# A change to a kernel

A Trainium2 kernel in raw Bass. Each change is traced through the code before it is run; then its result is given, and at the end why.

## The inputs

From the reference program:

~~~python
D_MODEL = 1024
BATCH = 1
SEQ = 512
DEPTH = 2
CHUNK = 64
SB_HEADS = 4
SB_HEAD_DIM = 64
SB_BLOCK = 128
GDN_HEADS = 4
GDN_HEAD_DIM = 128
GDN_CONV = 4
SC_WIDTH = 256
SC_CONV = 3
D_FF = 2816
PLE_DIM = 256
LN_EPS = 1e-5
NORM_EPS = 1e-6
ALPHA = (2 * DEPTH) ** 0.25
BETA = (8 * DEPTH) ** -0.25
SB_WIDTH = SB_HEADS * SB_HEAD_DIM
GDN_WIDTH = GDN_HEADS * GDN_HEAD_DIM
MIX_WIDTH = SB_WIDTH + GDN_WIDTH + SC_WIDTH
OFF_SB = 3 * SB_WIDTH
OFF_GDN_QKV = OFF_SB + 3 * GDN_WIDTH
OFF_GDN_Z = OFF_GDN_QKV + GDN_WIDTH
OFF_GDN_A = OFF_GDN_Z + GDN_HEADS
OFF_GDN_B = OFF_GDN_A + GDN_HEADS
IN_COLS = OFF_GDN_B + 3 * SC_WIDTH
HEAD_DIM = 128
N_MEM_TOK = 256
MEM_HEADS = 4
MEM_W = MEM_HEADS * HEAD_DIM
A_GROUPS = ((128, 1), (512, 4), (2048, 16))
N_A_GROUPS = len(A_GROUPS)
A_HEADS = 8
A_W = A_HEADS * HEAD_DIM
B_Q_HEADS = 8
B_KV_HEADS = 2
B_GROUP = B_Q_HEADS // B_KV_HEADS
B_W = B_Q_HEADS * HEAD_DIM
B_KV_W = B_KV_HEADS * HEAD_DIM
MIX_W = A_W
BRANCH_W = MIX_W + MEM_W
def setup_inputs(seed=0):
    out = dict(first_inputs(seed))
    for name, value in second_inputs(seed + 1).items():
        if name != "x":
            out[name + "_2"] = value
    return out
def setup_inputs(seed=0):
    import zlib
    import numpy as np
    out = dict(_drawn_inputs(seed))
    spreads = {}
    factors = {'gdn_norm_w': 8.0,
     'ple_b_gate': 8.0,
     'norm_g_2': 8.0,
     'mem_norm_g_2': 8.0,
     'mem_qn_g_2': 8.0,
     'mem_kn_g_2': 8.0,
     'qn_a_2': 8.0,
     'kn_a_2': 8.0,
     'qn_b_2': 8.0,
     'kn_b_2': 8.0}
    for name, (base, spread) in spreads.items():
        noise = np.random.default_rng([zlib.crc32(name.encode()), seed]).standard_normal(out[name].shape)
        drawn = base * np.exp(spread * noise) if base else spread * noise
        out[name] = __import__('jax').numpy.asarray(drawn.astype(out[name].dtype))
    for name, factor in factors.items():
        out[name] = (out[name] * factor).astype(out[name].dtype)
    return out
~~~

## The kernel

This version passes the check below. Parts that the changes do not touch are left out, as marked.

~~~python
from collections import namedtuple
from contextlib import ExitStack, contextmanager
import numpy as np
import concourse.bass as bass
from concourse import mybir
P = 128
S = 512
D = 1024
DC = D // P
DEPTH = 2
FF = 2816
FFC = FF // P
# ... lines 13 to 17 left out
NT = S // P
# ... lines 19 to 51 left out
LEVELS = 7
N_MAT = M_LEVEL + LEVELS
STEPS = LEVELS * NT
# ... lines 55 to 85 left out
BASE = unit_bases()
def build(nc, T):
    g = Chip()
    with ExitStack() as ctx:
# ... lines 90 to 101 left out
        g.XH, _ = place("x_hi", (P, DC, S), F32R)
        g.XL, _ = place("x_lo", (P, DC, S), F32R)
        g.T, squares = place("T", (P, 7, S), F32)
        g.SQ, _ = place("square_parts", (P, 2, S), F32R, squares)
        g.vec, _ = place("vec", (P, N_VEC), F32)
# ... lines 107 to 114 left out
        def over(name, shape, dt, kib):
            t, off = place(name, shape, dt, arena + kib * 1024)
            assert off + int(np.prod(shape[1:])) * (2 if dt == BF16 else 4) <= end, name
            return t
        g.CV = over("conv_qkv", (P, 12, S), F32, 0)
        g.PR = over("proj_rest", (P, 16, S), F32, 24)
# ... lines 121 to 123 left out
        g.SP = over("sb_softplus", (P, 2, 1280), F32, 72)
        g.M = over("delta_m", (P, 4, S), F32, 32)
        g.E = over("delta_e", (P, 4, S), F32, 40)
        g.DD = over("delta_d", (P, 4, 2 * P), F32, 52)
        g.XS = over("delta_x", (P, 2, 2, P), F32, 56)
        g.EA = over("delta_ea", (P, 2, 2 * P), F32, 58)
        g.C = over("delta_c", (P, 2, S), F32, 60)
# ... lines 131 to 138 stand in the diff
        g.PH = over("ple_hi", (P, 2, S), F32R, 4)
        g.PL = over("ple_lo", (P, 2, S), F32R, 8)
        g.PP = over("ple_proj", (P, 2, S), F32, 12)
        g.VV = over("v_tok", (P, 3, 4, S), F32, 0)
        g.QR = over("qk", (P, 2, 6, S), F32, 24)
        g.O = over("o", (P, 12, S), F32, 48)
        g.MASK = over("masks", (P, NT, 768), BF16, 72)
# ... lines 146 to 162 left out
        g.ps = ctx.enter_context(nc.psum_tensor("ps", [P, 8, S], F32))
        g.flat = g.ps[:, :, :].rearrange("p b n -> p (b n)")
        names = """x_landed const_landed arena_landed ple_landed mem_landed mem_stored hi_ready lo_ready unit_done consts_done
            silu_done gated_done hhi_done hlo_done y_done ylate_done late_mm ysum_done sq_done sqsum_done stat_done
            var_done std_done centre_done norm_done x_done xhi_done xlo_done mean_sq rsq_done rsum_done xsum_done mem_sq mem_sum mem_stat mem_std mem_rms dve_link act_link out_landed
            ph_done pl_done sig_done proj_evac cvs_done z_done
            sbvt_done sbv_copied z_mm zs_done ln_done sp_done suf_done arg_done att_done sbo_done
# ... lines 170 to 176 stand in the diff
        g.s = namedtuple("Semaphores", names)(*(ctx.enter_context(nc.semaphore(n)) for n in names))
        g.raw_landed = [ctx.enter_context(nc.semaphore(f"raw_landed{i}")) for i in range(RING)]
        block = ctx.enter_context(nc.Block())
        block.sync(lambda sp: sync_program(nc, sp, g, T))
        block.gpsimd(lambda pool: pool_program(nc, pool, g, T))
        block.scalar(lambda act: act_program(nc, act, g, T))
# ... lines 183 to 249 left out
def between(ops):
    out, held = [], []
    for op in ops:
        if isinstance(op, Sum):
            held.append(op)
        elif isinstance(op, Unit):
# ... lines 256 to 278 left out
def square_cols(r, width):
    return slice(r % 2 * N_MEM, r % 2 * N_MEM + N_MEM) if width == N_MEM else slice(0, width)
def normed(g, r):
    if r in range(R_MEM[0], R_MEM[0] + 8) or r in range(R_MEM[1], R_MEM[1] + 8):
        t = r % 8
        return g.MK[:, t, :] if t < 4 else g.MQ[:, t - 4, :]
    if r < R_MEM[1]:
        return g.QR[:, (r - R_A) // 6 % 2, (r - R_A) % 6, :]
    return g.BK[:, r - R_B, :] if r < R_B + 2 else g.BQ[:, r - R_B - 2, :]
V_SB, V_CONV, V_SC, V_Z = 1, 7, 19, 25
# ... lines 289 to 295 stand in the diff
    return v % 4 if v < SB_START else 3 + (v - SB_START) % 3
def sb_head(v, lag):
    h, rest = divmod(v - SB_START - lag, SB_STEP)
    return h if rest == 0 and 0 <= h < HEADS else None
def sb_out(g, t):
    return g.T[:, (6, 0)[t], :]
# ... lines 302 to 311 left out
HALVES = (slice(0, HALF), slice(HALF, S))
# ... lines 313 to 315 left out
def early(n):
    return DC - len(late(n))
EARLY_AT = [sum(early(m) for m in range(n)) for n in range(9)]
# ... lines 319 to 322 left out
def y_early(n, j):
    return EARLY_AT[n] + j + 1
# ... lines 325 to 367 left out
def sync_program(nc, sp, g, T):
    s = g.s
    w = T["weights"]
    def load(k, u, wait):
        src = w[u, :, :]
        if wait is not None:
            sp.wait_ge(s.lo_ready, wait)
# ... lines 375 to 379 left out
    sp.dma_start(g.vec[:, :], T["vecs"]).then_inc(s.const_landed, 16)
    sp.dma_start(g.mat[:, :, :], T["mats"]).then_inc(s.const_landed, 16)
    sp.dma_start(g.MEM[:, :, :], T["mem_t"]).then_inc(s.mem_landed, 16)
    with sp.Fori(1, N_UNITS // RING) as i:
        for k in range(RING):
            src = w[bass.ds(sp.snap(i * RING + k), 1), :, :].rearrange("a p n -> p (a n)")
            sp.wait_ge(s.lo_ready, i * RING + (k - RING + 1))
# ... lines 387 to 389 left out
    for j in range(DC):
        sp.wait_ge(s.y_done, Y_TAIL + 8 + j + 1)
        sp.dma_start(T["out"][:, j, :], g.Y[:, j, :]).then_inc(s.out_landed, 16)
    sp.wait_ge(s.out_landed, 16 * DC)
def pool_program(nc, pool, g, T):
    s = g.s
    def low(k, ready):
        pool.wait_ge(s.hi_ready, ready)
        for part in (slice(0, UNIT // 2), slice(UNIT // 2, UNIT)):
            ins = pool.tensor_tensor(g.wl[:, k, part], g.raw[:, k, part], g.wh[:, k, part], ALU.subtract)
        ins.then_inc(s.lo_ready, 1)
# ... lines 401 to 412 left out
    def square_low(r, width):
        cols = square_cols(r, width)
        pool.wait_ge(s.sqhi_done, parts(r))
        pool.tensor_tensor(g.SQ[:, 0, cols], g.T[:, 0, cols], g.SQ[:, 1, cols], ALU.subtract).then_inc(s.sqlo_done, 1)
    at = 0
    for m in range(DEPTH):
        for n in range(NT):
# ... lines 420 to 424 left out
            pool.tensor_tensor(q, q, g.EG[:, n, :].rearrange("p (h q) -> p h q", h=4), ALU.mult)\
                .then_inc(s.qdec_done, 1)
# ... lines 427 to 437 left out
def act_program(nc, act, g, T):
    s, ps, flat = g.s, g.ps, g.flat
    link = Link(act, s.act_link)
    fn = nc.scalar.activation
    eps_ffn, eps_ln, eps_rms, one = (g.small[:, 15, k:k + 1] for k in range(4))
    def vec(name, k, n=1):
        return g.vec[:, VEC[name][0] + k:VEC[name][0] + k + n]
    def log_exp_tables():
        act.preload_act_table_set("natural_log_exp_and_others")
    def hi(u0, i=0):
# ... lines 448 to 451 left out
        if u0 >= RING:
            act.wait_ge(s.unit_done, i * RING + (u0 - RING + 1))
        fn(g.wh[:, k, :], g.raw[:, k, :], ACT.Copy).then_inc(s.hi_ready, 1)
# ... lines 455 to 464 left out
    def square(n, j, half=None):
        cols = slice(0, S) if half is None else HALVES[half]
        if j >= 2:
            act.wait_ge(s.sqsum_done, summed(n, j - 2))
        if half is None:
            act.wait_ge(s.y_done, y_early(n, j))
        else:
            act.wait_ge(s.ylate_done, y_late(n, half, j))
        fn(g.T[:, 2 + j % 2, cols], g.Y[:, j, cols], ACT.Square).then_inc(s.sq_done, 1)
    def inv_sqrt(out, src, scale, eps, sem):
        link(fn(out, src, ACT.Ln, scale=scale, bias=eps))
        fn(out, out, ACT.Exp, scale=-0.5).then_inc(sem, 1)
    def mean_square(n, half):
        act.wait_ge(s.stat_done, stat(n, half, 1))
        total, _ = norm_bank(g, n, half)
        fn(g.T[:, 0, HALVES[half]], total, ACT.Square, scale=1.0 / D).then_inc(s.mean_sq, 1)
# ... lines 481 to 486 left out
        fn(rstd, log, ACT.Exp, scale=-0.5).then_inc(s.std_done, 1)
# ... lines 488 to 491 left out
        link(fn(log, total, ACT.Ln, scale=1.0 / D, bias=eps_rms))
        fn(rstd, log, ACT.Exp, scale=-0.5).then_inc(s.std_done, 1)
    def norm(n, eps, units, gates=None, middle=None):
        if n == 0:
            act.wait_ge(s.const_landed, 32)
            fn(g.ones[:, :], g.mat[:, M_ONES, :], ACT.Copy).then_inc(s.ones_done, 1)
# ... lines 498 to 513 left out
        for half in range(2):
            cols = HALVES[half]
            for j in range(DC):
                z, shift = norm_slot(g, n, j), vec("ln_b", 8 * n + j)
                act.wait_ge(s.norm_done, by_half(n, half, j))
                if n == 7:
                    if j >= 5:
                        act.wait_ge(s.rsum_done, rsum(0, half, j - 5))
                    fn(rms_square(g, 0, half, j), z, ACT.Square, bias=shift).then_inc(s.rsq_done, 1)
                else:
                    fn(g.XH[:, j, cols], z, ACT.Identity, bias=shift).then_inc(s.xhi_done, 1)
# ... lines 525 to 546 left out
    def x_square(j):
        act.wait_ge(s.y_done, Y_TAIL + j + 1)
# ... lines 549 to 552 left out
        fn(rms_square(g, 1, 0, j), g.Y[:, j, :], ACT.Square).then_inc(s.rsq_done, 1)
    def ffn(c, n):
        u0, v0 = BASE[f"in{c}"], BASE[f"out{c}"]
        act.preload_act_table(ACT.Silu)
        def pair(i):
            for k in range(2):
                act.wait_ge(s.unit_done, i * 4 + (u0 + 2 * k + 1))
# ... lines 560 to 582 left out
        if c == 3:
            for j in range(DC):
                act.wait_ge(s.sort_in, j + 1)
                fn(g.Y[:, j, :], g.T[:, 4 + j % 2, :], ACT.Copy).then_inc(s.sort_out, 1)
# ... lines 587 to 598 left out
        def arena():
            act.wait_ge(s.unit_done, v0 + FFC)
# ... lines 601 to 606 left out
    def mix_hi(m, k, chunk, src):
        fn(g.XH[:, chunk, :], src, ACT.Copy).then_inc(s.mixhi_done, 1)
    def mixer(m):
        u0 = BASE[f"mix{m}"]
        for v in range(29):
            if v == 28:
                act.preload_act_table(ACT.Silu)
                act.wait_ge(s.unit_done, u0 + 29)
            for t in qk_tiles(v):
                if t >= 3:
                    act.wait_ge(s.qkn_done, 8 * m + t - 2)
                fn(g.T[:, 4 + t % 3, :], g.CV[:, t, :], ACT.Square).then_inc(s.qksq_done, 1)
# ... lines 619 to 627 left out
            if V_DECAY <= v < V_DECAY + NT:
                n = v - V_DECAY
                act.wait_ge(s.gb_mm, 4 * m + n + 1)
                fn(g.EG[:, n, :], ps[:, 0, :], ACT.Exp).then_inc(s.eg_done, 1)
                act.wait_ge(s.dec_in, 4 * m + n + 1)
                link(fn(g.T[:, 4, :], g.T[:, 4, :], ACT.Exp))
                fn(g.T[:, 5, :], g.T[:, 5, :], ACT.Exp).then_inc(s.dec_out, 1)
# ... lines 635 to 649 left out
            if v == V_SBO:
                act.wait_ge(s.sbo_done, 4 * m + 4)
                act.wait_ge(s.gb_mm, 4 * m + 1)
                for k in range(2):
                    fn(sb_out(g, k), ps[:, 6 + k, :], ACT.Copy).then_inc(s.so_done, 1)
# ... lines 655 to 667 left out
            if v == V_GATES:
# ... lines 669 to 671 left out
                link(fn(g.small[:, 2, :], g.small[:, 2, :], ACT.Ln, bias=one))
                link(fn(g.small[:, 4, :], g.small[:, 1, :], ACT.Exp, scale=-1.0))
                fn(g.small[:, 8, 0:4], vec("a_log", 4 * m, 4), ACT.Exp).then_inc(s.gates_out, 1)
            if v in (17, 19):
                act.preload_act_table(ACT.Silu)
                for t in range(0, 8) if v == 17 else range(8, 12):
                    act.wait_ge(s.proj_evac, 29 * m + V_CONV + t + 1)
                    fn(g.CV[:, t, :], g.CV[:, t, :], ACT.Silu).then_inc(s.cvs_done, 1)
                log_exp_tables()
                act.wait_ge(s.cvs_done, 12 * m + (8 if v == 17 else 12))
        def turned(j):
            if j < STEPS - NT:
                act.wait_ge(s.turn_done, m * (STEPS - NT) + j + 1)
                fn(g.DD[:, j % NT, 0:2 * P], ps[:, 5 + 2 * (j % 2), 0:2 * P], ACT.Copy).then_inc(s.dcopy_done, 1)
        for j in range(2):
            turned(j)
        for e in range(m * (STEPS - NT), (m + 1) * (STEPS - NT)):
            j = e - m * (STEPS - NT) + NT
            act.wait_ge(s.xmat_done, m * STEPS + j + 1)
# ... lines 691 to 693 left out
            for h in range(2):
                at = slice(64 * h, 64 * h + 64)
                fn(g.XS[at, j % 2, :, at], x[at, :, at], ACT.Copy).then_inc(s.xcopy_done, 1)
# ... lines 697 to 700 left out
            if j in (11, 13):
                k = (j - 11) // 2
                act.wait_ge(s.proj_evac, 29 * m + V_SC + 5 + k)
                mix_hi(m, 2 + k, 6 + k, g.PR[:, 12 + k, :])
            if j in (15, 18, 21, 24):
                k = j // 3 - 5
# ... lines 707 to 732 stand in the diff
            hi(v0 + j + 4)
            square(n, j)
        norm(n, eps_ln, [v0 + 10, v0 + 11])
    def ple(l):
        n, u0 = 4 * l + 3, BASE[f"ple{l}"]
        act.wait_ge(s.ple_landed, 16 * (l + 1))
        for k in range(2):
            fn(g.PH[:, k, :], g.PT_[:, k, :], ACT.Copy).then_inc(s.ph_done, 1)
        hi(u0 + 4)
        act.preload_act_table(ACT.Sigmoid)
        for j in range(early(n)):
            if j == 4:
                hi(u0 + 9)
            act.wait_ge(s.unit_done, max(gate_unit(u0, j), u0 + PROJ_UNIT[j // 4]) + 1)
            if j == 5:
                for t in range(2):
                    fn(g.PP[:, t, :], ps[:, 6 + t, :], ACT.Copy).then_inc(s.proj_copied, 1)
            if j >= 2:
                act.wait_ge(s.y_done, y_early(n, j - 2))
            fn(g.T[:, 4 + j % 2, :], ps[:, j % 4, :], ACT.Sigmoid, bias=vec("ple_b", 8 * l + j))\
# ... lines 753 to 757 left out
        def gate(j, half):
            cols, out = HALVES[half], g.T[:, 4 + j % 2, HALVES[half]]
            if half == 0:
                act.wait_ge(s.late_mm, 2 * n + j - 5)
                act.wait_ge(s.y_done, y_early(n, j - 2))
            else:
                act.wait_ge(s.unit_done, gate_unit(u0, j) + 1)
            link(fn(out, ps[:, LATE_BANK[3][j, half], 0:HALF], ACT.Exp, scale=-1.0,
                    bias=g.small[:, 12, 8 * l + j:8 * l + j + 1]))
            link(fn(out, out, ACT.Ln, bias=one))
# ... lines 768 to 770 left out
    def qk_square(r, src, width=S):
# ... lines 772 to 776 left out
        cols = square_cols(r, width)
# ... lines 778 to 782 left out
        fn(g.T[:, 0, cols], src, ACT.Square).then_inc(s.qsq_done, 1)
        if r not in FAST:
            act.wait_ge(s.qsq_done, r + 1)
            fn(g.SQ[:, 1, cols], g.T[:, 0, cols], ACT.Copy).then_inc(s.sqhi_done, 1)
# ... lines 787 to 792 left out
        fn(rms_of(g, r, width), log, ACT.Exp, scale=-0.5).then_inc(s.qrs_done, 1)
    flat_t = g.T[:, :, :].rearrange("p a b -> p (a b)")
    def group(op):
        e0, n, k = op
        if 1 <= k <= n:
# ... lines 798 to 802 left out
            fn(flat_t[:, 2560:2560 + width], flat[:, 6 * S:6 * S + width], ACT.Copy).then_inc(s.ptc_done, 1)
# ... lines 804 to 814 left out
    def memory_squares():
        for j in range(DC):
            if j >= 2:
                act.wait_ge(s.mem_sum, j - 1)
            fn(g.T[:, 1 + j % 2, 0:N_MEM], g.MEM[:, j, :], ACT.Square).then_inc(s.mem_sq, 1)
# ... lines 820 to 823 left out
    def memory_split(i):
        for j in range(DC):
            act.wait_ge(s.mem_rms, 8 * i + j + 1)
            fn(g.NH[i][:, j, :], g.T[:, 1 + j % 2, 0:N_MEM], ACT.Copy).then_inc(s.memhi_done, 1)
# ... lines 828 to 836 left out
    def memory(i):
        u0 = BASE["AB"][i]
        def split(part, after):
            _, _, slots = rms_bank(g, i, part)
            for j in range(DC):
                act.wait_ge(s.rms_done, rsq(i, part, j))
                fn(g.XH[:, j, X_PARTS[i][part]], slots[j % 2], ACT.Copy).then_inc(s.xhi_done, 1)
# ... lines 844 to 873 left out
    def finish(i, t):
# ... lines 875 to 879 left out
        if t >= 1:
            act.wait_ge(s.gout_done, 12 * i + t)
            fn(g.OH[:, t - 1, :], g.O[:, t - 1, :], ACT.Copy).then_inc(s.ohi_done, 1)
    def attend(i):
# ... lines 884 to 888 left out
        for op in PLANS[i]:
            if not isinstance(op, Unit):
                item(op)
            else:
# ... lines 893 to 897 left out
                if op.kind == "gate":
                    act.wait_ge(s.unit_done, op.u + 1)
                    if op.t == 0:
                        act.wait_ge(s.qk_done, (R_MEM[1], R_B + 10)[i])
                    fn(g.G[:, op.t, :], ps[:, op.t % 2, :], ACT.Copy).then_inc(s.gate_done, 1)
# ... lines 903 to 926 left out
    for j in range(DC):
        fn(g.XH[:, j, :], g.Y[:, j, :], ACT.Copy).then_inc(s.xhi_done, 1)
# ... lines 929 to 940 left out
def dve_program(nc, dve, g, T):
    s, ps, flat = g.s, g.ps, g.flat
    link = Link(dve, s.dve_link)
    v = nc.vector
    ones, ident, upper = g.mat[:, M_ONES, :], g.mat[:, M_IDENT, :], g.mat[:, M_UPPER, :]
    def vec(name, k, n=1):
        return g.vec[:, VEC[name][0] + k:VEC[name][0] + k + n]
    def heads(x):
        return x.rearrange("p (h q) -> p h q", h=4)
# ... lines 950 to 955 left out
    def add_up(acc, sq, j, sem, count):
        if j == 0:
            v.tensor_copy(acc, sq).then_inc(sem, 1)
        else:
            v.tensor_tensor(acc, acc, sq, ALU.add).then_inc(sem, 1)
        dve.wait_ge(sem, count)
    def sum_y(n, j, half=None):
        cols = slice(0, S) if half is None else HALVES[half]
        if half is None:
            dve.wait_ge(s.y_done, y_early(n, j))
# ... lines 966 to 969 left out
        cols = slice(0, S) if half is None else HALVES[half]
# ... lines 971 to 975 left out
    def norm(n, write, middle=None):
# ... lines 977 to 1000 left out
        def scaled(half, j):
            _, rstd = norm_bank(g, n, half)
            dve.wait_ge(s.centre_done, by_half(n, half, j))
            if half or j >= 2:
                dve.wait_ge(s.x_done, by_half(n, half, j - 2))
                if n < 7:
                    dve.wait_ge(s.xlo_done, x_split(n + 1, half, j - 2))
            v.scalar_tensor_tensor(out=norm_slot(g, n, j), in0=g.Y[:, j, HALVES[half]], scalar=vec("ln_g", 8 * n + j),
                                   in1=rstd, op0=ALU.mult, op1=ALU.mult).then_inc(s.norm_done, 1)
        def low(half, j):
            if n < 7:
                cols = HALVES[half]
                dve.wait_ge(s.xhi_done, x_split(n + 1, half, j))
                dve.wait_ge(s.x_done, by_half(n, half, j))
                v.scalar_tensor_tensor(out=g.XL[:, j, cols], in0=norm_slot(g, n, j), scalar=vec("ln_b", 8 * n + j),
                                       in1=g.XH[:, j, cols], op0=ALU.add, op1=ALU.subtract).then_inc(s.xlo_done, 1)
# ... lines 1017 to 1032 left out
    def ffn(c, n):
        u0, v0 = BASE[f"in{c}"], BASE[f"out{c}"]
        def pair(i):
            for k in range(2):
                j = bass.ds(i * 2 + k, 1)
                dve.wait_ge(s.silu_done, i * 2 + (FFC * c + k + 1))
                dve.wait_ge(s.unit_done, i * 4 + (u0 + 2 * k + 2))
# ... lines 1040 to 1048 left out
                v.tensor_tensor(g.HL[:, j, :].rearrange("p a n -> p (a n)"), g.T[:, 6, :],
                                g.HH[:, j, :].rearrange("p a n -> p (a n)"), ALU.subtract).then_inc(s.hlo_done, 1)
# ... lines 1051 to 1072 left out
        def write(j, half=None):
# ... lines 1074 to 1076 left out
            v.scalar_tensor_tensor(out=g.Y[:, j, cols], in0=g.Y[:, j, cols], scalar=2 * ALPHA, in1=src,
                                   op0=ALU.mult, op1=ALU.add).then_inc(ready, 1)
        for j in range(early(n)):
            if j:
                sum_sq(n, j - 1)
            if j < 6:
                dve.wait_ge(s.unit_done, v0 + FFC // 2 + (-(-FFC * (j - 3) // DC) if j >= 4 else 0))
# ... lines 1084 to 1087 left out
        def write_late(j, half):
            if half == 0:
                dve.wait_ge(s.late_mm, 2 * n + 2)
            else:
                dve.wait_ge(s.unit_done, v0 + FFC)
            write(j, half)
        norm(n, write_late)
    def mix_low(m, k, chunk, src):
        dve.wait_ge(s.mixhi_done, 8 * m + k + 1)
        v.tensor_tensor(g.XL[:, chunk, :], src, g.XH[:, chunk, :], ALU.subtract).then_inc(s.mixlo_done, 1)
    def mixer(m):
# ... lines 1099 to 1124 left out
        def gate_short(t, src):
            v.tensor_tensor(g.PR[:, 12 + t, :], g.PR[:, 12 + 2 * t, :], src, ALU.mult).then_inc(s.proj_evac, 1)
        def decays(n):
# ... lines 1128 to 1130 left out
            v.tensor_tensor(g.small[:, 6, 4 * n:4 * n + 4], heads(ps[:, 0, :])[:, :, P - 1],
                            g.small[:, 5, 4 * n:4 * n + 4], ALU.subtract).then_inc(s.kd_in, 1)
# ... lines 1133 to 1136 left out
            dve.wait_ge(s.dec_out, e + 1)
# ... lines 1138 to 1142 left out
        def coupling(j):
            lev = j // NT
            mask, src, out = g.mat[:, M_LEVEL + lev, :], g.M[:, j % NT, :], g.C[:, j % 2, :]
            if j >= 2:
                dve.wait_ge(s.xmat_done, m * STEPS + j - 1)
# ... lines 1148 to 1155 left out
        def even_blocks(j):
            lev = j // NT + 1
            dve.wait_ge(s.e_done, m * STEPS + j + 1)
            if j >= 2:
                dve.wait_ge(s.turn_done, m * (STEPS - NT) + j - 1)
            v.tensor_copy(packed(g.EA[:, j % 2, :], lev), blocks(g.E[:, j % NT, :], lev, 0)).then_inc(s.ea_done, 1)
        def step(j):
# ... lines 1163 to 1167 left out
            if j < NT:
                dve.wait_ge(s.xmat_done, m * STEPS + j + 1)
                v.tensor_tensor(heads(g.E[:, k, :]), over_heads(ident), heads(ps[:, k, :]), ALU.subtract)\
                    .then_inc(s.e_done, 1)
            else:
                bank, lev = 4 + 2 * (k % 2), j // NT
                part = blocks(g.E[:, k, :], lev, 1)
                dve.wait_ge(s.e_done, m * STEPS + j - NT + 1)
                dve.wait_ge(s.ymat_done, m * (STEPS - NT) + j - NT + 1)
                v.tensor_tensor(part, part, packed(ps[:, bank, 0:2 * P], lev), ALU.subtract).then_inc(s.e_done, 1)
# ... lines 1178 to 1181 left out
        for w in range(29):
# ... lines 1183 to 1185 left out
            dve.wait_ge(s.unit_done, u0 + w + 1)
# ... lines 1187 to 1195 left out
            else:
                k = w - V_SB + 4 if w < V_CONV else w - V_Z
                v.tensor_copy(g.PR[:, k, :], src).then_inc(s.proj_evac, 1)
# ... lines 1199 to 1223 left out
            if h is not None:
                dve.wait_ge(s.suf_done, 4 * m + h + 1)
                v.tensor_tensor(g.ZS[:, h % 2, :], g.ZS[:, h % 2, :], flat[:, 0:1280], ALU.subtract)\
                    .then_inc(s.arg_done, 1)
            if w == V_GATES + 1:
                dve.wait_ge(s.gates_out, m + 1)
                ga, sp, gg, beta = (g.small[:, k, :] for k in (0, 2, 3, 4))
                link(v.scalar_tensor_tensor(out=sp, in0=ga, scalar=0.0, in1=sp, op0=ALU.max, op1=ALU.add))
                link(v.tensor_tensor(small4(2), small4(2),
                                     g.small[:, 8, 0:4].unsqueeze(1).broadcast_to([P, 4, 4]), ALU.mult))
                v.tensor_scalar(gg, sp, -1.0, None, ALU.mult).then_inc(s.g_done, 1)
                link(v.tensor_scalar(beta, beta, 1.0, None, ALU.add))
                link(v.reciprocal(beta, beta))
                dve.wait_ge(s.g_done, m + 1)
                for n in range(NT):
                    v.tensor_tensor(heads(g.T[:, n, :]), over_heads(upper), over_cols(3, n), ALU.mult)\
                        .then_inc(s.ug_done, 1)
            for t in qk_tiles(w):
                dve.wait_ge(s.ssr_done, 8 * m + t + 1)
                v.scalar_tensor_tensor(out=g.CV[:, t, :], in0=g.CV[:, t, :], scalar=SCALE if t < 4 else 1.0,
                                       in1=g.T[:, 4 + t % 3, :], op0=ALU.mult, op1=ALU.mult).then_inc(s.qkn_done, 1)
            if w == V_DECAY - 1:
# ... lines 1246 to 1250 left out
                link(v.tensor_tensor(g.small[:, 7, :], g.small[:, 7, :], g.small[:, 4, :], ALU.mult))
            if V_DECAY <= w < V_DECAY + NT:
                decays(w - V_DECAY)
            if w >= V_TURN:
                n = w - V_TURN
                dve.wait_ge(s.vt_done, 4 * m + n + 1)
                v.tensor_tensor(g.CV[:, 8:12, n * P:(n + 1) * P], heads(ps[:, 7, :]), over_cols(4, n), ALU.mult)\
                    .then_inc(s.vb_done, 1)
            if w == 27:
                for j in range(2):
# ... lines 1261 to 1307 stand in the diff
            src, ready = (ps[:, OUT_BANK[j % 4], :], s.y_done) if half is None else \
                (ps[:, LATE_BANK[1][j, half], 0:HALF], s.ylate_done)
            v.scalar_tensor_tensor(out=g.Y[:, j, cols], in0=g.Y[:, j, cols], scalar=ALPHA, in1=src,
                                   op0=ALU.mult, op1=ALU.add).then_inc(ready, 1)
        for j in range(early(n)):
            if j:
                sum_sq(n, j - 1)
            dve.wait_ge(s.unit_done, v0 + j + 1)
            write(j)
            sum_y(n, j)
        def write_late(j, half):
            if half == 0:
                dve.wait_ge(s.late_mm, 2 * n + j - 5)
            else:
                dve.wait_ge(s.unit_done, v0 + j + 1)
            write(j, half)
        norm(n, write_late)
    def ple(l):
        n = 4 * l + 3
        for k in range(2):
            dve.wait_ge(s.ph_done, 2 * l + k + 1)
            v.tensor_tensor(g.PL[:, k, :], g.PT_[:, k, :], g.PH[:, k, :], ALU.subtract).then_inc(s.pl_done, 1)
        def write(j, half=None):
            cols = slice(0, S) if half is None else HALVES[half]
            proj = ps[:, 4 + j % 4, cols] if half is None else g.PP[:, j - 6, cols]
            link(v.tensor_tensor(g.T[:, 6, cols], g.T[:, 4 + j % 2, cols], proj, ALU.mult))
            v.scalar_tensor_tensor(out=g.Y[:, j, cols], in0=g.Y[:, j, cols], scalar=ALPHA, in1=g.T[:, 6, cols],
                                   op0=ALU.mult, op1=ALU.add).then_inc(s.y_done if half is None else s.ylate_done, 1)
        for j in range(early(n)):
# ... lines 1337 to 1339 left out
            if j:
                dve.wait_ge(s.y_done, y_early(n, j - 1))
# ... lines 1342 to 1348 left out
        def write_late(j, half):
            dve.wait_ge(s.sig_done, 10 * l + 2 * half + j + 1)
            dve.wait_ge(s.proj_copied, 2 * l + j - 5)
            if j == 6 and half == 0:
                dve.wait_ge(s.y_done, y_early(n, 5))
# ... lines 1354 to 1375 left out
    def qk_raw(r, u, out, bank, width=S):
        dve.wait_ge(s.unit_done, u + 1)
# ... lines 1378 to 1385 left out
    def qk_rope(r, u):
# ... lines 1387 to 1389 left out
        dve.wait_ge(s.unit_done, u + 1)
# ... lines 1391 to 1405 left out
        v.tensor_tensor(x[0:n, :], x[0:n, :], partner, ALU.add).then_inc(s.qraw_done, 1)
# ... lines 1407 to 1445 left out
    def memory_raw(i):
        dve.wait_ge(s.unit_done, BASE["AB"][i] + 2)
        for t in range(2):
            v.tensor_copy(g.MK[:, t, :], key_out(g, i, t)).then_inc(s.qraw_done, 1)
    def x_norm(i, part):
        cols = X_PARTS[i][part]
        _, rstd, slots = rms_bank(g, i, part)
        def low(j):
            dve.wait_ge(s.xhi_done, X_SPLIT + rsq(i, part, j))
            v.tensor_tensor(g.XL[:, j, cols], slots[j % 2], g.XH[:, j, cols], ALU.subtract).then_inc(s.xlo_done, 1)
# ... lines 1456 to 1466 left out
    def memory_values(i):
        dve.wait_ge(s.unit_done, BASE["AB"][i] + 6)
# ... lines 1469 to 1489 left out
    def value_copy(op, c):
# ... lines 1491 to 1493 left out
        else:
            dve.wait_ge(s.unit_done, op.u + 1)
# ... lines 1496 to 1532 left out
    def tail(i):
# ... lines 1534 to 1536 left out
        for half in range(2):
# ... lines 1538 to 1540 left out
            dve.wait_ge(s.unit_done, u0 + 6 * half + 6)
            for j in range(4 * half, 4 * half + 4):
                v.tensor_tensor(g.Y[:, j, :], g.Y[:, j, :], ps[:, j, :], ALU.add).then_inc(s.y_done, 1)
# ... lines 1544 to 1548 left out
    for j in range(DC):
        dve.wait_ge(s.xhi_done, j + 1)
        v.tensor_tensor(g.XL[:, j, :], g.Y[:, j, :], g.XH[:, j, :], ALU.subtract).then_inc(s.xlo_done, 1)
# ... lines 1552 to 1566 left out
def pe_program(nc, pe, g, T):
    s, ps, flat = g.s, g.ps, g.flat
    mm = nc.tensor.matmul
# ... lines 1570 to 1572 left out
    def tile(u0, i, out, xh, xl, mid=(), joins=None):
        wh, wl = weight(u0)
        pe.wait_ge(s.lo_ready, i * RING + (u0 + 1))
        for kc in range(DC):
# ... lines 1577 to 1587 left out
        ins.then_inc(s.unit_done, 1)
    def split_tiles(q, u0, outs):
        def part(half, tiles, last):
            cols = HALVES[half]
            for kc in range(DC):
# ... lines 1593 to 1599 left out
                for t in tiles:
                    wh, _ = weight(u0 + t)
                    ins = mm(outs[t][:, cols], wh[:, c], g.XL[:, kc, cols], start=False, stop=kc == DC - 1)
                    if last and kc == DC - 1:
                        ins.then_inc(s.unit_done, 1)
                if tiles == (0, 1) and kc == 2:
                    stats(q - 1, 1)
        pe.wait_ge(s.lo_ready, u0 + 2)
        part(0, (0, 1), False)
        pe.wait_ge(s.lo_ready, u0 + 3)
        part(0, (2,), False)
        part(1, (0, 1, 2), True)
    def first_tiles(q, u0, outs):
# ... lines 1613 to 1615 left out
        pe.wait_ge(s.lo_ready, u0 + len(outs))
        for kc in range(DC):
# ... lines 1618 to 1624 left out
            for t, out in enumerate(outs):
                wh, _ = weight(u0 + t)
                ins = mm(out, wh[:, c], g.XL[:, kc, :], start=False, stop=kc == DC - 1)
                if kc == DC - 1:
                    ins.then_inc(s.unit_done, 1)
    def out_phase(v0, chunks, hi, lo, ready, halves=2):
        per = chunks // 2
        for half in range(halves):
            u0 = v0 + per * half
            def unit(k, i, first, last):
                u = u0 + k
                wh, wl = weight(u)
                pe.wait_ge(s.lo_ready, i * RING + (u + 1))
# ... lines 1638 to 1651 left out
                ins.then_inc(s.unit_done, 1)
# ... lines 1653 to 1662 left out
    def half_tile(out, u, half, ready):
        wh, wl = weight(u)
        cols = HALVES[half]
        if half == 0:
            pe.wait_ge(s.lo_ready, u + 1)
        for kc in range(DC):
# ... lines 1669 to 1673 left out
    def out_tiles(u0, n):
        def block(q, out, cols):
            kc, u = q % FFC, u0 + q // DC
            wh, wl = weight(u)
            if q % DC == 0 or q == 3 * FFC:
                pe.wait_ge(s.lo_ready, u + 1)
# ... lines 1680 to 1683 left out
        for q in range(3 * FFC):
            ins = block(q, ps[:, 4 + q // FFC, :], slice(0, S))
            if q % DC == DC - 1:
                ins.then_inc(s.unit_done, 1)
# ... lines 1688 to 1691 left out
        pe.wait_ge(s.y_done, y_early(n, 3))
        for q in range(3 * FFC, 4 * FFC):
            ins = block(q, ps[:, LATE_BANK[0][7, 1], 0:HALF], HALVES[1])
            if q % DC == DC - 1:
                ins.then_inc(s.unit_done, 1)
# ... lines 1697 to 1699 left out
        cols = HALVES[half]
# ... lines 1701 to 1727 left out
    def ffn(c, n):
        u0, v0 = BASE[f"in{c}"], BASE[f"out{c}"]
# ... lines 1730 to 1749 left out
        out_phase(v0, FFC, g.HH, g.HL, lambda k, half, i: pe.wait_ge(s.hlo_done, i * 8 + (FFC * c + 2 * k + 2)), 1)
        out_tiles(v0 + FFC // 2, n)
    def join_x(m, j):
        k, lev = j % NT, j // NT
        pe.wait_ge(s.c_done, m * STEPS + j + 1)
        if lev:
            pe.wait_ge(s.e_done, m * STEPS + j - NT + 1)
# ... lines 1757 to 1765 left out
    def mixer(m):
        u0 = BASE[f"mix{m}"]
        first_tiles(mixer_norm(m), u0, [ps[:, b, :] for b in range(3)])
        for v in range(3, 29):
# ... lines 1770 to 1846 left out
            if v >= V_TURN:
# ... lines 1848 to 1857 left out
                if n:
                    pe.wait_ge(s.vb_done, 4 * m + n)
# ... lines 1860 to 1863 left out
        def join_y(j):
            k = j % NT
            pe.wait_ge(s.xcopy_done, 2 * (m * (STEPS - NT) + j - NT + 1))
            pe.wait_ge(s.e_done, m * STEPS + j - 1)
            pe.wait_ge(s.dcopy_done, m * (STEPS - NT) + j - NT + 1)
# ... lines 1869 to 1872 left out
        def join_turn(j):
            k = j % NT
            pe.wait_ge(s.ea_done, m * (STEPS - NT) + j + 1)
            if j >= 2:
                pe.wait_ge(s.dcopy_done, m * (STEPS - NT) + j - 1)
            for pair in range(2):
                c = slice(pair * P, (pair + 1) * P)
                ins = nc.tensor.transpose(ps[:, 5 + 2 * (k % 2), c], g.EA[:, k % 2, c], ident)
            ins.then_inc(s.turn_done, 1)
        for j in range(2, STEPS + 1):
            if j < STEPS:
                join_x(m, j)
            if j == 3:
                pe.wait_ge(s.kd_done, 4 * m + 4)
                pe.wait_ge(s.vb_done, 4 * m + 4)
# ... lines 1888 to 1891 left out
            if 0 <= j - 2 < STEPS - NT:
                join_turn(j - 2)
        v0 = BASE[f"mixout{m}"]
        pe.wait_ge(s.lo_ready, v0 + 3)
        pe.wait_ge(s.mixlo_done, 8 * m + 4)
        def out_chunk(t, kc, first=False, last=False):
            wh, wl = weight(v0 + t)
            c, out = slice(kc * P, (kc + 1) * P), ps[:, OUT_BANK[t], :]
            mm(out, wh[:, c], g.XH[:, kc, :], start=first, stop=False)
            mm(out, wh[:, c], g.XL[:, kc, :], start=False, stop=False)
            return mm(out, wl[:, c], g.XH[:, kc, :], start=False, stop=last)
        def output_sum(n):
            pe.wait_ge(s.osq_done, 4 * m + n + 1)
            if n:
                pe.wait_ge(s.osr_done, 4 * m + n)
# ... lines 1907 to 1929 stand in the diff
                    c = slice(h * P, (h + 1) * P)
                    ins = mm(ps[:, 3, c], g.KD[:, n, c], g.VN[:, c], start=True, stop=True)
# ... lines 1932 to 1958 stand in the diff
            half_tile(ps[:, LATE_BANK[1][j, 0], 0:HALF], v0 + j, 0, s.late_mm)
        half_tile(ps[:, LATE_BANK[1][6, 1], 0:HALF], v0 + 6, 1, s.unit_done)
        stats(n, 0)
        half_tile(ps[:, LATE_BANK[1][7, 1], 0:HALF], v0 + 7, 1, s.unit_done)
    def ple(l):
        n, u0 = 4 * l + 3, BASE[f"ple{l}"]
        def projection(half):
            u = u0 + PROJ_UNIT[half]
            wh, wl = weight(u)
            pe.wait_ge(s.lo_ready, u + 1)
            for jj in range(4):
                for kk in range(2):
                    c = slice((2 * jj + kk) * P, (2 * jj + kk + 1) * P)
# ... lines 1972 to 1974 left out
            ins.then_inc(s.unit_done, 1)
# ... lines 1976 to 1978 left out
        tile(gate_unit(u0, 3), 0, ps[:, 3, :], g.XH, g.XL)
        pe.wait_ge(s.y_done, y_early(n, 1))
        tile(gate_unit(u0, 4), 0, ps[:, 0, :], g.XH, g.XL)
        pe.wait_ge(s.y_done, y_early(n, 3))
        projection(1)
        tile(gate_unit(u0, 5), 0, ps[:, 1, :], g.XH, g.XL)
        for j in late(n):
            half_tile(ps[:, LATE_BANK[3][j, 0], 0:HALF], gate_unit(u0, j), 0, s.late_mm)
        pe.wait_ge(s.y_done, y_early(n, 5))
        half_tile(ps[:, LATE_BANK[3][6, 1], 0:HALF], gate_unit(u0, 6), 1, s.unit_done)
        stats(n, 0)
        half_tile(ps[:, LATE_BANK[3][7, 1], 0:HALF], gate_unit(u0, 7), 1, s.unit_done)
    def value_unit(u, v, kks, width, hi, lo, cols, banks, mid=(), freed=None, after=None):
        wh, wl = weight(u)
        pe.wait_ge(s.lo_ready, u + 1)
# ... lines 1994 to 2014 left out
        ins.then_inc(s.unit_done, 1)
# ... lines 2016 to 2078 left out
    def memory(i):
# ... lines 2080 to 2101 left out
        else:
            pe.wait_ge(s.y_done, Y_TAIL + 4)
# ... lines 2104 to 2296 left out
    T = {k: nc.dram_tensor("in_" + k, a.shape, mybir.dt.from_np(a.dtype), kind="ExternalInput").ap()
         for k, a in arrays.items()}
# ... lines 2299 to 2305 left out
~~~

## The check

Each version is built for the chip and then run in the instruction-level simulator with its race detector on. The run must end, and the outputs must be finite and agree with the reference within bounds. A version can fail by a data race, a semaphore race, a deadlock, NaN or inf, wrong values, a read of memory that it has not written, or a refusal by the build. The simulator fills memory that was never written with NaN and refuses most reads of bytes that still belong to an earlier tile. The race detector takes semaphore waits and drains, with what follows from them, as order. Queue order serves between TensorE's matmuls and transposes, except in the row-tile case below; on another engine it does not order a compute instruction's write after an earlier compute instruction's read, whatever the distance. It also counts as data races, when nothing orders them, two engines on one PSUM bank and 32-partition quadrant, reads included; two matmuls from different row tiles of one tiling mode into one bank and quadrant; and two Pool instructions in which different Q7 cores both read or both write the same 16 partitions, the cores being counted from each operand's start partition. A wait on an engine's compute instruction covers its earlier compute instructions. Most reads of SBUF or PSUM bytes last written under another tensor's name are refused, padding included.

## Change 1, to the kernel above

~~~diff
--- before.py
+++ after.py
@@ -131,8 +131,8 @@
         g.QKM = over("delta_qk", (P, 4, S), F32, 64)
         g.KD = over("delta_k", (P, 4, S), F32, 72)
         g.EG = over("delta_eg", (P, 4, S), F32, 80)
-        g.ST = over("delta_state", (P, S), F32, 32)
-        g.RT = over("delta_r", (P, S), F32, 34)
+        g.ST = over("delta_state", (P, 2, S), F32, 32)
+        g.SD = over("delta_decayed", (P, S), F32, 60)
         g.VN = over("delta_vnew", (P, S), F32, 36)
         g.TM = over("delta_tmp", (P, S), F32, 38)
         g.PT_ = over("ple_p", (P, 2, S), F32, 0)
@@ -170,7 +170,7 @@
             mixsrc_done mixhi_done mixlo_done qksq_done ss_done ssr_done qkn_done
             ab_t gates_in gates_out g_done gcol_mm gcol_done ug_done gb_mm eg_done kd_in so_done egc_done
             xzero_done ea_done dec_in dec_out kk_mm m_done kt_done kd_done vt_done vb_done c_done xmat_done xcopy_done ymat_done turn_done dcopy_done
-            e_done qdec_done ks_done r_done vn_mm vn_done o_mm o_copied ds_mm s_done osq_done oss_mm osr_done
+            e_done qdec_done ks_done r_done vn_mm vn_done o_mm ogate_done ds_mm s_done osq_done oss_mm osr_done
             value_mm rope_read memhi_done memlo_done qraw_done qsq_done sqhi_done sqlo_done ones_done qss_mm qrs_done qk_done vcopy_done
             s_mm smax_done p_done pn_done pt_mm ptc_done o_mm2 o_done gate_done silu_g_done gout_done ohi_done olo_done proj_copied
             sort_in sort_out rms_done""".split()
@@ -289,7 +289,7 @@
 SB_START, SB_STEP = 5, 4
 V_VT, V_GATES, V_SBO = 7, 8, 24
 V_QKN, V_DECAY, V_TURN = 20, 23, 25
-OUT_BANK = (5, 6, 7, 4)
+OUT_BANK = (5, 6, 7, 3)
 def qk_tiles(v):
     return range(3 * (v - V_QKN), min(3 * (v - V_QKN) + 3, 8)) if V_QKN <= v < V_DECAY else ()
 def mix_bank(v):
@@ -707,26 +707,23 @@
                 act.wait_ge(s.proj_evac, 29 * m + V_Z + k + 1)
                 fn(g.PR[:, k, :], g.PR[:, k, :], ACT.Silu).then_inc(s.z_done, 1)
         log_exp_tables()
-        for n in range(NT + 2):
+        for n in range(NT + 1):
             if n < NT:
-                o = g.CV[:, 0:4, n * P:(n + 1) * P]
                 act.wait_ge(s.vn_mm, 4 * m + n + 1)
                 if n >= 1:
                     act.wait_ge(s.o_mm, 4 * m + n)
                 fn(g.VN[:, :], ps[:, 1, :], ACT.Copy).then_inc(s.vn_done, 1)
                 if n == 0:
                     hi(u0 + 32)
-            if 1 <= n <= NT:
+            if n:
                 act.wait_ge(s.oss_mm, 4 * m + n)
                 inv_sqrt(g.T[:, n - 1, :], ps[:, 4, :], 1.0 / P, eps_rms, s.osr_done)
             if n < NT:
                 act.wait_ge(s.o_mm, 4 * m + n + 1)
-                fn(o, ps[:, 2, :].rearrange("p (h q) -> p h q", h=4), ACT.Copy).then_inc(s.o_copied, 1)
-                act.wait_ge(s.o_copied, 4 * m + n + 1)
-                fn(g.T[:, n, :].rearrange("p (h q) -> p h q", h=4), o, ACT.Square).then_inc(s.osq_done, 1)
-            if n >= 2:
-                cols = slice((n - 2) * P, (n - 1) * P)
-                act.wait_ge(s.mixsrc_done, 4 * m + n - 1)
+                fn(g.T[:, n, :], ps[:, 2, :], ACT.Square).then_inc(s.osq_done, 1)
+            if n:
+                cols = slice((n - 1) * P, n * P)
+                act.wait_ge(s.mixsrc_done, 4 * m + n)
                 fn(g.XH[:, 2:6, cols], g.CV[:, 0:4, cols], ACT.Copy).then_inc(s.mixhi_done, 1)
         n, v0 = mixer_norm(m), BASE[f"mixout{m}"]
         for j in range(early(n)):
@@ -1261,47 +1258,58 @@
                     coupling(j)
                 for h in range(2):
                     v.memset(g.XS[64 * h:64 * h + 64, :, :, 64 - 64 * h:P - 64 * h], 0.0).then_inc(s.xzero_done, 1)
+        r = g.T[:, 4, :]
         for j in range(2, STEPS):
             step(j)
+            if j == STEPS // 2:
+                dve.wait_ge(s.vb_done, 4 * m + 4)
+                dve.wait_ge(s.dec_out, 4 * m + 4)
+                v.tensor_copy(heads(r), g.CV[:, 8:12, 0:P]).then_inc(s.r_done, 1)
         def gated(n):
-            if 1 <= n <= NT:
-                cols = slice((n - 1) * P, n * P)
-                o = g.CV[:, 0:4, cols]
-                dve.wait_ge(s.osr_done, 4 * m + n)
-                dve.wait_ge(s.z_done, 4 * m + 4)
-                link(v.scalar_tensor_tensor(out=o, in0=o, scalar=vec("gnorm", m), in1=heads(g.T[:, n - 1, :]),
-                                            op0=ALU.mult, op1=ALU.mult))
-                v.tensor_tensor(o, o, g.PR[:, 0:4, cols], ALU.mult).then_inc(s.mixsrc_done, 1)
-            if n >= 2:
-                cols = slice((n - 2) * P, (n - 1) * P)
-                dve.wait_ge(s.mixhi_done, 8 * m + 4 + n - 1)
-                v.tensor_tensor(g.XL[:, 2:6, cols], g.CV[:, 0:4, cols], g.XH[:, 2:6, cols], ALU.subtract)\
-                    .then_inc(s.mixlo_done, 1)
+            cols = slice(n * P, (n + 1) * P)
+            dve.wait_ge(s.osq_done, 4 * m + n + 1)
+            dve.wait_ge(s.z_done, 4 * m + 4)
+            v.scalar_tensor_tensor(out=g.CV[:, 0:4, cols], in0=heads(ps[:, 2, :]), scalar=vec("gnorm", m),
+                                   in1=g.PR[:, 0:4, cols], op0=ALU.mult, op1=ALU.mult).then_inc(s.ogate_done, 1)
+        def scaled(n):
+            o = g.CV[:, 0:4, n * P:(n + 1) * P]
+            dve.wait_ge(s.osr_done, 4 * m + n + 1)
+            dve.wait_ge(s.ogate_done, 4 * m + n + 1)
+            v.tensor_tensor(o, o, heads(g.T[:, n, :]), ALU.mult).then_inc(s.mixsrc_done, 1)
+        def low(n):
+            cols = slice(n * P, (n + 1) * P)
+            dve.wait_ge(s.mixhi_done, 8 * m + 4 + n + 1)
+            v.tensor_tensor(g.XL[:, 2:6, cols], g.CV[:, 0:4, cols], g.XH[:, 2:6, cols], ALU.subtract)\
+                .then_inc(s.mixlo_done, 1)
+        dve.wait_ge(s.e_done, (m + 1) * LEVELS * NT)
         for n in range(NT):
             e = 4 * m + n
             cols = slice(n * P, (n + 1) * P)
-            dve.wait_ge(s.vb_done, 4 * m + 4)
-            dve.wait_ge(s.e_done, (m + 1) * LEVELS * NT)
-            if n == 0:
-                v.tensor_copy(heads(g.RT[:, :]), g.CV[:, 8:12, cols]).then_inc(s.r_done, 1)
-            else:
+            if n:
                 dve.wait_ge(s.ks_done, 3 * m + n)
                 link(v.tensor_tensor(heads(g.TM[:, :]), heads(ps[:, 0, :]), over_cols(7, n), ALU.mult))
-                v.tensor_tensor(heads(g.RT[:, :]), g.CV[:, 8:12, cols], heads(g.TM[:, :]), ALU.subtract)\
+                dve.wait_ge(s.vn_mm, e)
+                v.tensor_tensor(heads(r), g.CV[:, 8:12, cols], heads(g.TM[:, :]), ALU.subtract)\
                     .then_inc(s.r_done, 1)
-            if n < NT - 1:
+                gated(n - 1)
+            if n >= 2:
+                low(n - 2)
+            if n == 0:
+                dve.wait_ge(s.ds_mm, 3 * m + 1)
+                v.tensor_copy(g.ST[:, 1, :], ps[:, 3, :]).then_inc(s.s_done, 1)
+            elif n < NT - 1:
+                decay = heads(g.EG[:, n, :])[:, :, P - 1:P].broadcast_to([P, 4, P])
+                dve.wait_ge(s.s_done, 3 * m + n)
+                link(v.tensor_tensor(heads(g.SD[:, :]), heads(g.ST[:, n % 2, :]), decay, ALU.mult))
+                dve.wait_ge(s.o_mm, e)
                 dve.wait_ge(s.ds_mm, 3 * m + n + 1)
-                if n == 0:
-                    v.tensor_copy(g.ST[:, :], ps[:, 3, :]).then_inc(s.s_done, 1)
-                else:
-                    dve.wait_ge(s.o_mm, e + 1)
-                    decay = heads(g.EG[:, n, :])[:, :, P - 1:P].broadcast_to([P, 4, P])
-                    link(v.tensor_tensor(heads(g.ST[:, :]), heads(g.ST[:, :]), decay, ALU.mult))
-                    v.tensor_tensor(g.ST[:, :], g.ST[:, :], ps[:, 3, :], ALU.add).then_inc(s.s_done, 1)
-                dve.wait_ge(s.s_done, 3 * m + n + 1)
-            gated(n)
-        gated(NT)
-        gated(NT + 1)
+                v.tensor_tensor(g.ST[:, (n + 1) % 2, :], g.SD[:, :], ps[:, 3, :], ALU.add).then_inc(s.s_done, 1)
+            if n:
+                scaled(n - 1)
+        gated(NT - 1)
+        low(NT - 2)
+        scaled(NT - 1)
+        low(NT - 1)
         n, v0 = mixer_norm(m), BASE[f"mixout{m}"]
         def write(j, half=None):
             cols = slice(0, S) if half is None else HALVES[half]
@@ -1907,23 +1915,25 @@
             mm(ps[:, 4, :], ones, g.T[:, n, :], start=True, stop=True).then_inc(s.oss_mm, 1)
         pe.wait_ge(s.e_done, (m + 1) * STEPS)
         for n in range(NT):
-            e, cols, kc = 4 * m + n, slice(n * P, (n + 1) * P), (0, 1, 6, 7)[n]
+            e, cols = 4 * m + n, slice(n * P, (n + 1) * P)
             if n:
+                state = g.ST[:, n % 2, :]
                 pe.wait_ge(s.s_done, 3 * m + n)
                 for h in range(HEADS):
                     c = slice(h * P, (h + 1) * P)
-                    ins = mm(ps[:, 0, c], g.CV[:, 4 + h, cols], g.ST[:, c], start=True, stop=True)
+                    ins = mm(ps[:, 0, c], g.CV[:, 4 + h, cols], state[:, c], start=True, stop=True)
                 ins.then_inc(s.ks_done, 1)
-            out_chunk(0, kc, n == 0)
+                for kc in (0, 1, 6) if n < 3 else (1, 6, 7):
+                    out_chunk(n - 1, kc, kc == 0)
             pe.wait_ge(s.r_done, e + 1)
             for h in range(HEADS):
                 c = slice(h * P, (h + 1) * P)
-                ins = mm(ps[:, 1, c], g.E[:, n, c], g.RT[:, c], start=True, stop=True)
+                ins = mm(ps[:, 1, c], g.E[:, n, c], g.T[:, 4, c], start=True, stop=True)
             ins.then_inc(s.vn_mm, 1)
             if n:
                 output_sum(n - 1)
             else:
-                out_chunk(1, kc, True)
+                out_chunk(2, 0, True)
             pe.wait_ge(s.vn_done, e + 1)
             if n < NT - 1:
                 for h in range(HEADS):
@@ -1932,27 +1942,27 @@
                 ins.then_inc(s.ds_mm, 1)
             pe.wait_ge(s.qdec_done, 4 * m + 4)
             if n:
-                pe.wait_ge(s.o_copied, e)
+                pe.wait_ge(s.ogate_done, e)
             for h in range(HEADS):
                 c = slice(h * P, (h + 1) * P)
                 if n:
-                    mm(ps[:, 2, c], g.ST[:, c], g.CV[:, h, cols], start=True, stop=False)
+                    mm(ps[:, 2, c], state[:, c], g.CV[:, h, cols], start=True, stop=False)
                 ins = mm(ps[:, 2, c], g.VN[:, c], g.QKM[:, n, c], start=n == 0, stop=True)
             ins.then_inc(s.o_mm, 1)
-            if n:
-                out_chunk(1, kc)
-            out_chunk(2, kc, n == 0)
+        out_chunk(0, 7)
+        out_chunk(1, 7)
         output_sum(NT - 1)
+        pe.wait_ge(s.lo_ready, v0 + 4)
+        for kc in (0, 1, 6, 7):
+            out_chunk(3, kc, kc == 0)
         n = mixer_norm(m)
         pe.wait_ge(s.mixlo_done, 8 * m + 8)
-        for kc in range(2, 6):
-            for t in range(3):
+        for t in range(4):
+            for kc in range(2, 6):
                 ins = out_chunk(t, kc, last=kc == 5)
-                if kc == 5:
-                    ins.then_inc(s.unit_done, 1)
-        for j in range(3, early(n)):
-            if j >= 4:
-                pe.wait_ge(s.y_done, y_early(n, j - 4))
+            ins.then_inc(s.unit_done, 1)
+        for j in range(4, early(n)):
+            pe.wait_ge(s.y_done, y_early(n, j - 4))
             tile(v0 + j, 0, ps[:, OUT_BANK[j % 4], :], g.XH, g.XL)
         pe.wait_ge(s.y_done, y_early(n, 3))
         for j in late(n):
~~~

### Trace

1. The diff, hunk by hunk.
   - Arena: `g.ST` becomes (P,2,S) at 32 KiB (bytes 32–36). `g.RT` goes. `g.SD` (2 KiB) is placed at 60 over `g.C`.
   - Semaphores: `o_copied` becomes `ogate_done`.
   - `OUT_BANK` goes from (5,6,7,4) to (5,6,7,3).
   - ACT: the copy of o to CV goes, `Square` reads bank 2 directly, and the XH copy moves one trip earlier.
   - DVE: r lives in `g.T[:, 4, :]`, with r for n=0 written at step j=14. New `gated`, `scaled` and `low`; the state alternates over two slots.
   - PE: the states alternate, the out chunks are redistributed, and a fourth tile (t=3, bank 3) is interleaved.

2. Space and aliases. ST covers exactly the old ST and RT bytes, so nothing grows. `M` fills 32–40, PR[0:4] fills 24–32 and VN starts at 36, so ST[0] and ST[1] alias only M[0] and M[1] (and PR rows 4, 5). SD at 60–62 aliases C[0]. Can PE still be reading C when SD is written? C[0] is last read by join_x(26). Step(27) waits `ymat_done` of join_y(27), which PE issues after join_x(27). DVE then waits `e_done` at (m+1)*28 before the loop, so C and M are finished. SD, ST[1] and ST[0] are each written under their own names before any read. This closes on `dve.wait_ge(s.e_done, (m + 1) * LEVELS * NT)`.

3. r in T[4] at j=14. Earlier users of T[4] include the qk squares and the first of the two Exp calls; the second, on T[5], raises `dec_out`. The new `dve.wait_ge(s.dec_out, 4 * m + 4)` covers ACT's writes. DVE's own earlier reads in `decays` precede its couplings; PE waits `c_done`, DVE waits `xmat_done`, and a wait on an engine's compute instruction covers its earlier compute instructions. SB output uses T[6] and T[0], not T[4]. The full bodies of `decays` and of the Pool program are left out, so no other reader can be checked there. `vb_done` 4m+4 is raised by DVE itself at w=25..28, before the steps, so it does not block. Shapes: heads(r) is [P,4,128], as is CV[8:12,0:P].

4. r for n≥1. Is T[4] overwritten while PE streams it? n=1: `dve.wait_ge(s.vn_mm, e)` with e=4m+1 means that PE finished the n=0 product. n=3: vn_mm 4m+3 covers n=2. TM at n=2 is rewritten after ks_done 3m+2, which PE raises after waiting r_done 4m+2, so the earlier read of TM is over. r_done rises four times per m, matching PE's `e + 1`.

5. State slots.
   - n=0: wait ds_mm 3m+1, write ST[1], s_done 3m+1.
   - n=1: wait s_done 3m+1, SD = ST[1]*decay under `link`, wait o_mm 4m+1 and ds_mm 3m+2, write ST[0].
   - n=2: SD is rewritten after s_done 3m+2, which covers its last read. ST[1] is rewritten after o_mm 4m+2, which covers PE's n=1 reads by both ks and o.
   - n=3: no state is made, so the counts are three each.

   PE reads `g.ST[:, n % 2, :]`: n=1 slot 1, n=2 slot 0, n=3 slot 1, each after s_done 3m+n. Bank 3 is rewritten by ds at n only after s_done 3m+n, when DVE has read the previous contents.

6. Bank 2, now read by two engines. PE writes o(n) and raises o_mm; ACT squares it and raises osq_done; DVE `gated(n)` waits osq_done 4m+n+1, then reads; PE's next o waits `ogate_done` e. The PSUM page of the Trainium skill makes two readers on one bank and quadrant a collision, but ACT's read is complete before DVE's starts. `scalar_tensor_tensor` takes one PSUM tensor, `ps[:, 2, :]`; PR is in SBUF and gnorm is a pointer scalar, so the page's limit of one PSUM tensor input is kept. The output overwrites the q columns in CV: PE's readers of them ended at o_mm, and Pool's qdec ended before o_mm through `qdec_done`.

7. T rows and CV chain. ACT writes squares to T[n]; PE sums them into bank 4; ACT waits oss_mm, then overwrites T[n] with the inverse root. `scaled(n)` waits osr_done and its own ogate_done, multiplies, and raises mixsrc_done; ACT copies to XH; `low` waits mixhi_done 8m+4+n+1. T[0] at n=0 held SB output: PE waited mixlo_done 8m+4 before the first product, so that use is finished. Algebra: (o·g·z)·rstd, with rstd taken from o squared before gating, equals the old product.

8. Is there a cycle?
   - n=1: PE does ks, waits r_done 4m+2 (DVE needs ks and vn_mm 4m+1), then output_sum(0) on osq 4m+1, ds, and o on ogate 4m+1. DVE's gated(0) needs only osq 4m+1. `scaled(0)` waits osr 4m+1, which ACT gives after oss. ACT waits mixsrc 4m+1 only after its o_mm 4m+2.
   - n=2: low(0) needs mixhi 8m+5, given at ACT's n=1 end, after scaled(0).
   - n=3: gated(2) needs osq 4m+3; low(1) needs mixhi 8m+6; scaled(2) needs osr 4m+3 from output_sum(2).
   - Tail: gated(3) on osq 4m+4, low(2) on 8m+7, scaled(3) on osr 4m+4 from output_sum(3), low(3) on 8m+8.

   No wait looks forward. All counts reach 4 per m, with mixlo 4+4.

9. Output chunks. t=0: 0,1,6 at n=1 and 7 after. t=1: the same at n=2. t=2: 0 at n=0 with start, then 1,6,7 at n=3. t=3: 0,1,6,7 after the loop. All then add 2–5. Each tile starts once, on chunk 0, and stops at 5. Banks 5 and 7 were last read by ACT's transposed copies, covered by dcopy_done in join_y(27); bank 6 by DVE steps, covered by e_done.

10. Bank 3 for t=3: DVE's last read raised s_done 3m+3, awaited by PE at n=3. Unit v0+3: `hi(u0 + 32)` at n=0 precedes, provided v0 is u0+29, as 29 mixer units suggest; that call needs no unit of the output phase unless RING is below 4, which is not printed. Unit_done order t=0..3 matches DVE's `v0 + j + 1`. j=4 reuses bank 5 after y_early(n,0), j=5 bank 6 after y_early(n,1). LATE_BANK is left out, but `pe.wait_ge(s.y_done, y_early(n, 3))` frees bank 3 before the late tiles. Bank 4, no longer an output bank, was last read by ACT before osr 4m+4, which mixlo 8m+8 covers.

11. Remaining neighbours. VN is rewritten at n after o_mm 4m+n, and ds(n-1) is earlier in PE order. Bank 1 is rewritten after vn_done. XL[2:6] and XH[2:6] are not read by the interleaved chunks 0, 1, 6, 7; PE reads 2–5 only after mixlo 8m+8. ACT's later `square` into T[2] and T[3] waits y_done, which follows the last `scaled`.

12. Weighing: no fault is found. The riskiest new access is r into T[4] in the middle of the joins, closed by the `dec_out` wait and later by `dve.wait_ge(s.vn_mm, e)`; next is the double read of bank 2, closed by osq_done. What remains open is unseen lines touching T[4] or bank numbers, and step 10's RING and v0. The forecast is a pass.

Verdict before the run: it passes the check (chance of passing: 87 in 100).

### Result

The version passed the check. It also gave the right result on a Trainium2 chip.

## Why change 1 passed

A near version failed with a data race:

~~~text
PsumBankConflict: PSUM bank conflict (core 0): DVE READ(ps) and the earlier Activation READ(ps) both use PSUM bank 2, partitions 0-31, and nothing orders them: the earlier instruction is Activation instruction #382 and engine DVE is only synchronized with Activation instructions through #380.
Prior Instruction I-1661 : ACT Activation wait:S[o_mm]>=1 out=[dt.float32@T_55_set:[[3584, 128], [1, 512]]] in=[dt.float32@ps_set+1024:[[4096, 128], [1, 512]], 0, 1, 0] func=ActivationFunctionType.Square  update:S[osq_done]++1
[cut]
~~~

From that version to this one:

~~~diff
--- before.py
+++ after.py
@@ -1268,5 +1268,5 @@
         def gated(n):
             cols = slice(n * P, (n + 1) * P)
-            dve.wait_ge(s.o_mm, 4 * m + n + 1)
+            dve.wait_ge(s.osq_done, 4 * m + n + 1)
             dve.wait_ge(s.z_done, 4 * m + 4)
             v.scalar_tensor_tensor(out=g.CV[:, 0:4, cols], in0=heads(ps[:, 2, :]), scalar=vec("gnorm", m),
@@ -1292,4 +1292,5 @@
                 v.tensor_tensor(heads(r), g.CV[:, 8:12, cols], heads(g.TM[:, :]), ALU.subtract)\
                     .then_inc(s.r_done, 1)
+                gated(n - 1)
             if n >= 2:
                 low(n - 2)
@@ -1306,5 +1307,5 @@
             if n:
                 scaled(n - 1)
-            gated(n)
+        gated(NT - 1)
         low(NT - 2)
         scaled(NT - 1)
~~~

The easiest place to break is PSUM bank 2, which now has two readers for each o(n). ACT takes `fn(g.T[:, n, :], ps[:, 2, :], ACT.Square)` and DVE's `gated(n)` reads `heads(ps[:, 2, :])`. The line that keeps them apart is `dve.wait_ge(s.osq_done, 4 * m + n + 1)`: the Square itself raises `osq_done`, so ACT has left the bank before DVE enters.

The near version waited there on `s.o_mm, 4 * m + n + 1`. That orders both readers after the PE product but not against each other. Its message names the pair: Activation instruction #382, a Square waiting `S[o_mm]>=1` and updating `S[osq_done]++1`, against a DVE read of bank 2 when DVE was synchronized only through #380.

The deciding rule is that two engines may not use one PSUM bank and quadrant unordered, reads included. The message shows it, and the Trainium skill's PSUM page states it for the chip, with ScalarE and VectorE reads colliding. On the other side, `pe.wait_ge(s.ogate_done, e)` holds the next o product until DVE has read, and so until ACT has too.

The other reuses close as well: r in `g.T[:, 4, :]` behind `dec_out` and `vn_mm`, and the state slots behind `o_mm` and `s_done`.

The trace in hindsight. The forecast was right. Step 6 decided it: it found the two readers of bank 2 and ordered them by `osq_done`, the line whose absence broke the near version. Step 8 is false in "All counts reach 4 per m": `ks_done`, `ds_mm` and `s_done` rise three times per m, as step 5 itself says of the state's counts, and the waits use 3m accordingly. Its "DVE's gated(0) needs only osq 4m+1" is also too narrow: `gated` waits `dve.wait_ge(s.z_done, 4 * m + 4)` too, which ACT raises before its loop. Its finding of no cycle stands. Step 2 is false in "alias only": `g.QR = over("qk", (P, 2, 6, S), F32, 24)` fills 24–48 KiB and so lies over both state slots as well, though the printed mixer lines do not use it and the old ST and RT held the same bytes. Step 3 rested on left-out Pool code and parts of `decays` for other readers of T[4], and step 10 on an unprinted RING and an assumed v0 = u0+29; the clean run settles these for this build.

To carry over. When a change drops a copy out of PSUM and lets two engines read the bank directly, check that one reader waits on the other's completion semaphore, since a shared wait on the matmul orders neither against the other.
